# A change to a kernel

A Trainium2 kernel in raw Bass. Each change is traced through the code before it is run; then its result is given, and at the end why.

## The inputs

From the reference program:

~~~python
D_MODEL = 1024
BATCH = 1
SEQ = 256
DEPTH = 2
CHUNK = 64
Q_BLOCK = 128
CONV_WIDTH = 1024
CONV_GROUPS = 16
CONV_K = 3
MLA_HEADS = 16
QK_NOPE = 64
QK_ROPE = 32
V_DIM = 64
Q_LORA = 256
KV_LORA = 128
ROPE_THETA = 10000.0
N_BRANCH = 2
D_FF_DENSE = 2816
N_EXPERTS = 8
TOP_K = 2
D_FF_EXPERT = 1792
N_DENSE = (DEPTH + 1) // 2
N_MOE = DEPTH // 2
EPS = 1e-6
IN_SIZES = (CONV_WIDTH, CONV_WIDTH, CONV_WIDTH, Q_LORA, KV_LORA + QK_ROPE, N_BRANCH * D_MODEL)
IN_COLS = sum(IN_SIZES)
kernel_name = "hybrid_shortconv_mla_moe_trunk"
_drawn_inputs = setup_inputs
def setup_inputs(seed: int = 0) -> dict:
    key = jax.random.key(seed)
    ks = jax.random.split(key, 32)
    def nrm(k, shape, fan_in):
        return jax.random.normal(k, shape, jnp.float32) * (fan_in ** -0.5)
    def gain(k, shape):
        return 1.0 + 0.05 * jax.random.normal(k, shape, jnp.float32)
    x = jax.random.normal(ks[0], (BATCH, SEQ, D_MODEL), jnp.float32)
    offset = jax.random.randint(ks[1], (BATCH,), 0, 64, dtype=jnp.int32) * CHUNK
    positions = offset[:, None] + jnp.arange(SEQ, dtype=jnp.int32)[None, :]
    H = MLA_HEADS
    return {
        "x": x,
        "positions": positions,
        "norm_mix": gain(ks[2], (DEPTH, D_MODEL)),
        "w_in": nrm(ks[3], (DEPTH, D_MODEL, IN_COLS), D_MODEL),
        "b_gate": 0.02 * jax.random.normal(ks[4], (DEPTH, N_BRANCH * D_MODEL), jnp.float32),
        "conv_w": nrm(ks[5], (DEPTH, CONV_K, 1, CONV_WIDTH), CONV_K),
        "w_conv_out": nrm(ks[6], (DEPTH, CONV_WIDTH, D_MODEL), CONV_WIDTH),
        "norm_q": gain(ks[7], (DEPTH, Q_LORA)),
        "norm_kv": gain(ks[8], (DEPTH, KV_LORA)),
        "w_uq": nrm(ks[9], (DEPTH, Q_LORA, H * (QK_NOPE + QK_ROPE)), Q_LORA),
        "w_ukv": nrm(ks[10], (DEPTH, KV_LORA, H * (QK_NOPE + V_DIM)), KV_LORA),
        "w_attn_out": nrm(ks[11], (DEPTH, H * V_DIM, D_MODEL), H * V_DIM),
        "w_mix_out": nrm(ks[12], (DEPTH, D_MODEL, D_MODEL), D_MODEL),
        "norm_ffn": gain(ks[13], (DEPTH, D_MODEL)),
        "dense_w_gate": nrm(ks[14], (N_DENSE, D_MODEL, D_FF_DENSE), D_MODEL),
        "dense_w_up": nrm(ks[15], (N_DENSE, D_MODEL, D_FF_DENSE), D_MODEL),
        "dense_w_down": nrm(ks[16], (N_DENSE, D_FF_DENSE, D_MODEL), D_FF_DENSE),
        "router_w": nrm(ks[17], (N_MOE, D_MODEL, N_EXPERTS), D_MODEL),
        "moe_w_gate": nrm(ks[18], (N_MOE, N_EXPERTS, D_MODEL, D_FF_EXPERT), D_MODEL),
        "moe_w_up": nrm(ks[19], (N_MOE, N_EXPERTS, D_MODEL, D_FF_EXPERT), D_MODEL),
        "moe_w_down": nrm(ks[20], (N_MOE, N_EXPERTS, D_FF_EXPERT, D_MODEL), D_FF_EXPERT),
        "norm_final": gain(ks[21], (D_MODEL,)),
    }
def setup_inputs(seed=0):
    import zlib
    import numpy as np
    out = dict(_drawn_inputs(seed))
    spreads = {}
    factors = {'norm_q': 2.828, 'norm_kv': 3.466}
    for name, (base, spread) in spreads.items():
        noise = np.random.default_rng([zlib.crc32(name.encode()), seed]).standard_normal(out[name].shape)
        drawn = base * np.exp(spread * noise) if base else spread * noise
        out[name] = __import__('jax').numpy.asarray(drawn.astype(out[name].dtype))
    for name, factor in factors.items():
        out[name] = (out[name] * factor).astype(out[name].dtype)
    return out
~~~

## The kernel

This version passes the check below. Parts that the changes do not touch are left out, as marked.

~~~python
from contextlib import ExitStack
import concourse.bass as bass
import numpy as np
from concourse import mybir
F32 = mybir.dt.float32
F32R = mybir.dt.float32r
I32 = mybir.dt.int32
U32 = mybir.dt.uint32
ACT = mybir.ActivationFunctionType
ALU = mybir.AluOpType
AX = mybir.AxisListType.X
ds = bass.ds
P = 128
D = 1024
KC = D // P
S = 256
NT = S // P
DEPTH = 2
CHUNK = 64
CONV_K = 3
HEADS, NOPE, ROPE, VD = 16, 64, 32, 64
QK = NOPE + ROPE
RH = ROPE // 2
Q_LORA, KV_LORA = 256, 128
LAT = Q_LORA + KV_LORA + ROPE
LC = (Q_LORA + KV_LORA) // P
F_DENSE, F_EXPERT, EXPERTS = 2816, 1792, 8
EPS = 1e-6
THETA = 10000.0
SCALE = float(QK) ** -0.5
MASKED = -1e30
NB = 512
HB = 256
HC = HB // P
SLOT = 2048
G_CHUNKS = ((0, 3), (3, 3), (6, 2))
COL_B, COL_C, COL_U, COL_LAT, COL_G = 0, D, 2 * D, 3 * D, 3 * D + LAT
BLK_LAT, BLK_CU, BLK_B, BLK_GATE0, BLK_UQ, BLK_UKV, BLK_CONV, BLK_GATE, BLK_ATT, BLK_MIX, MIXER = (
    0, 1, 5, 7, 8, 9, 10, 12, 15, 17, 19)
DENSE = F_DENSE // HB
MIX = (0, MIXER + DENSE)
FFN = (MIXER, 2 * MIXER + DENSE)
SLAB_SIZES = tuple(n * NB for _, n in G_CHUNKS)
LAT_SIZES = tuple(n * LAT for _, n in G_CHUNKS)
UQ_SIZES = (2 * NB,) * 3
UKV_SIZES = (2 * NB, NB, NB)
FFN_SIZES = (SLOT,) * 3
def mixer_sizes(b):
    return {BLK_LAT: LAT_SIZES, BLK_UQ: UQ_SIZES, BLK_UKV: UKV_SIZES, MIXER: FFN_SIZES}.get(b, SLAB_SIZES)
def raw_value(block, j, first):
    if j == 2:
        return 16 * (block + 1)
    doubled = {MIX[0]: 0, FFN[0]: 0, MIX[1]: DENSE, FFN[1]: DENSE}[first]
    return 16 * (first + doubled) + (32 if first in FFN else 16) * (block - first + 1)
GRANULE_AHEAD = {6 * g + s: (BLK_GATE + g + 1, j) for g in range(3) for s, j in ((2, 0), (4, 1), (6, 2))}
PAIR_CU, PAIR_B, PAIR_GATE0, PAIR_UQ, PAIR_UKV, PAIR_CONV, PAIR_GATE, PAIR_ATT, PAIR_MIX, PAIRS = (
    0, 4, 6, 7, 10, 14, 16, 19, 21, 23)
GATE_BLK = (BLK_GATE0, BLK_GATE, BLK_GATE + 1, BLK_GATE + 2)
GATE_PAIR = (PAIR_GATE0, PAIR_GATE, PAIR_GATE + 1, PAIR_GATE + 2)
GATE_SLOTS = 6
HALF = F_EXPERT // 2
HN, HK = HALF // 2, HALF // P
GU_N = 2 * KC
STEPS = 2 * EXPERTS
ROUNDS = 2
RAW_SLOTS, W_SLOTS, SLOT_W = 12, 6, 1024
GRANULES = [(r, k, n) for r in range(ROUNDS) for k in range(STEPS + 1) for n in range(GU_N + HK)
            if (k < STEPS if n < GU_N else k > 0)]
SEQ = {g: i for i, g in enumerate(GRANULES)}
PER_ROUND = len(GRANULES) // ROUNDS
def granule_width(n):
    return HALF if n < GU_N else D
def slot_history(slots):
    return [i - slots if i >= slots else None for i in range(len(GRANULES))]
RAW_BEFORE, W_BEFORE = slot_history(RAW_SLOTS), slot_history(W_SLOTS)
BETWEEN = {}
for k in range(1, STEPS):
    BETWEEN[k, 3], BETWEEN[k, 9] = ("hidden", k - 1, 0), ("hidden", k - 1, 1)
for e in range(EXPERTS - 1):
# ... lines 80 to 89 left out
BETWEEN_ORDER = [BETWEEN[at] for at in sorted(BETWEEN)]
TURN = {what: i for i, what in enumerate(BETWEEN_ORDER)}
def build_trunk(nc, x, positions, norm_mix, w_in, b_gate, conv_w, w_conv_out, norm_q, norm_kv, w_uq, w_ukv,
# ... lines 93 to 95 left out
    with ctx:
        sizeof = 4
        at = [(nc.sbuf_base + 31) // 32 * 32]
        def place(name, shape, dt=F32):
            t = nc.alloc_sbuf_tensor_at(name, shape, dt, offset=at[0])
            at[0] += (int(np.prod(shape[1:])) * sizeof + 31) // 32 * 32
            return t
        def regions(*groups):
            start, end, got = at[0], at[0], []
            for group in groups:
                at[0] = start
                got += [place(*t) for t in group]
                end = max(end, at[0])
            at[0] = end
            return got
        def sem(name):
            return ctx.enter_context(nc.semaphore(name))
# ... lines 113 to 122 left out
        NCOL = DEPTH * (CONV_K * KC + LC)
# ... lines 124 to 162 left out
        raw_slot = raw[:, :, :, :].rearrange("p a j (u n) -> p (a j u) n", n=SLOT_W)
        hi_slot, lo_slot = (b[:, :, :].rearrange("p j (u n) -> p (j u) n", n=SLOT_W) for b in (w_hi, w_lo))
# ... lines 165 to 171 left out
        bank = [ctx.enter_context(nc.psum_tensor(f"bank{i}", [P, NB], F32)) for i in range(8)]
        B_QK, B_S, B_PT, B_O = 4, 5, 6, 7
        B_T = 4
        B_LAT, B_LT = 4, 6
# ... lines 176 to 178 left out
        used = [sem(f"used{j}") for j in range(3)]
# ... lines 180 to 197 left out
        e_raw_in = [sem(f"e_raw_in{s}") for s in range(RAW_SLOTS)]
        e_hi_made, e_lo_made, e_used, e_silu_made, e_hid_made, e_hid_tr, e_hT_hi_made, e_hT_lo_made = (sem(n) for n in (
            "e_hi_made", "e_lo_made", "e_used", "e_silu_made", "e_hid_made", "e_hid_tr", "e_hT_hi_made", "e_hT_lo_made"))
# ... lines 201 to 203 left out
        B_GU, B_HT = 4, 6
        B_X, B_Y, B_GATE, B_UP = (2, 3), (0, 1), (4, 5), (6, 7)
        B_XHI, B_XLO = (4, 5, 6, 7), (2, 3, 0, 1)
        B_BACK = (4, 5, 6, 7)
        OUTS = 1 + PAIRS
        def by_dve(pair, t):
            return pair == PAIR_GATE0 or pair >= PAIR_GATE or (t == 0 and PAIR_UKV <= pair < PAIR_CONV)
        def wait_read(eng, L, pair, t):
            mine = [by_dve(p, t) == by_dve(pair, t) for p in range(PAIRS)]
            eng.wait_ge((dve_out if by_dve(pair, t) else act_out)[t], sum(mine) * L + sum(mine[:pair + 1]))
        def wait_residual(eng, N):
            if N == 0:
                eng.wait_ge(h_in, 16)
            elif N % 2:
                for t in range(NT):
                    wait_read(eng, N // 2, PAIRS - 1, t)
            else:
                eng.wait_ge(h_new, (4, 4 + 4 * EXPERTS)[N // 2 - 1])
        def wait_out(eng, L, pair, t):
            if pair == PAIR_UKV and t == 1:
                pair, t = pair + 1, 0
            if t == 0:
                eng.wait_ge(out_made, OUTS * L + 1 + pair + 1)
            else:
                b, j = ((BLK_CU + pair, 2) if pair < PAIR_UQ else (BLK_UQ, pair - PAIR_UQ) if pair < PAIR_UKV else
                        (BLK_UKV, pair - PAIR_UKV - 1) if pair < PAIR_CONV else (BLK_CONV + pair - PAIR_CONV, 2))
                eng.wait_ge(used[j], MIX[L] + b + 1)
        def wait_pair_free(eng, L, pair, t):
            if pair >= 2:
                wait_read(eng, L, pair - 2, t)
        def raw_of(i):
            return raw_slot[:, (i + RAW_SLOTS // 2) % RAW_SLOTS, 0:granule_width(GRANULES[i][2])]
        def w_of(slots, i):
            return slots[:, i % W_SLOTS, 0:granule_width(GRANULES[i][2])]
        def wait_x_read(eng, r, what):
            kind, n, q = what
            if kind == "hidden":
                eng.wait_ge(e_hT_lo_made, 2 * (STEPS * r + n) + q + 1)
            elif kind == "tokens_hi":
                eng.wait_ge(x_hi_in, 4 * (EXPERTS // 2 * r + n) + q + 1)
            elif kind == "tokens_lo":
                eng.wait_ge(x_lo_in, 4 * (EXPERTS // 2 * r + n) + q + 1)
            elif kind == "sel":
                eng.wait_ge(selT_in, EXPERTS // 2 * r + n + 1)
            else:
                eng.wait_ge(h_new, 4 + 4 * (EXPERTS * r + n) + q + 1)
        def second_round(eng, round_of, after=None):
            eng.wait_ge(flag_made, 1)
            over = eng.value_load(flag[0:1, 0:1], min_val=0, max_val=1)
            with eng.If(over > 0):
                round_of(1)
                if after is not None:
                    after()
        block = ctx.enter_context(nc.Block())
        @block.sync
        def _(sp):
            loaded_reg = sp.alloc_register("loaded")
            def load(b, j, first, parts, settled=False):
                at_span_start = isinstance(b, int) and b == first
                before = {FFN[0]: MIX[0], MIX[1]: FFN[0], FFN[1]: MIX[1]}.get(first) if at_span_start else first
# ... lines 264 to 267 left out
                if settled or b >= 2:
                    sp.wait_ge(lo_made[j], b - 1)
                if settled or b >= 1:
                    sp.wait_ge(raw_in[j], loaded)
                for dst, src in parts:
                    sp.dma_start(dst, src).then_inc(raw_in[j], 16)
            def slot(b, j, n, width):
                return raw[:, b % 2, j, 0:n * width].rearrange("p (c n) -> p c n", n=width)
            def slab(b, first, w, col, width=NB):
                for j, (c0, n) in enumerate(G_CHUNKS):
                    load(b, j, first, [(slot(b, j, n, width), w[:, c0:c0 + n, col:col + width])])
            def chunks(w):
                return w.rearrange("(c p) n -> p c n", p=P)
            def gate_up(b, i, first, w_gate, w_up, settled):
                for j in range(2):
                    dst = raw[:, b % 2, j, :].rearrange("p (c w n) -> p c w n", w=2, n=HB)
                    load(b, j, first, [(dst[:, :, n, :], w[:, 4 * j:4 * j + 4, ds(i * HB, HB)])
                                       for n, w in enumerate((w_gate, w_up))], settled)
            def down(b, i, first, w_down):
                load(b, 2, first, [(slot(b, 2, HC, D), w_down[:, ds(i * HC, HC), :])], True)
            def ffn(F, first, n, w_gate, w_up, w_down):
                gate_up(F, 0, first, w_gate, w_up, True)
                with sp.Fori(1, n) as i:
                    gate_up(F + i, i, first, w_gate, w_up, True)
                    down(F + i - 1, i - 1, first, w_down)
                down(F + n - 1, n - 1, first, w_down)
            sp.dma_start(h[:, :, :], x[0].rearrange("(t p) d -> p t d", p=P)).then_inc(h_in, 16)
            for L in range(DEPTH):
                B = MIX[L]
# ... lines 297 to 317 left out
                else:
                    def expert_loads(r):
                        for i in range(PER_ROUND * r, PER_ROUND * (r + 1)):
                            _, k, n = GRANULES[i]
                            if RAW_BEFORE[i] is None:
                                s = (i + RAW_SLOTS // 2) % RAW_SLOTS
                                sp.wait_ge(lo_made[s % 6 // 2], MIX[1] + (BLK_MIX, BLK_MIX + 1)[s < RAW_SLOTS // 2] + 1)
                            else:
                                sp.wait_ge(e_lo_made, RAW_BEFORE[i] + 1)
                            if n < GU_N:
                                w, c, col = (moe_w_gate, moe_w_up)[n // KC][0], n % KC, k % 2 * HALF
                                src = w[k // 2, c * P:(c + 1) * P, col:col + HALF]
                            else:
                                row = ((k - 1) % 2 * HK + n - GU_N) * P
                                src = moe_w_down[0][(k - 1) // 2, row:row + P, :]
                            sp.dma_start(raw_of(i), src).then_inc(e_raw_in[i % RAW_SLOTS], 16)
                    expert_loads(0)
                    second_round(sp, expert_loads)
            for t in range(NT):
                sp.wait_ge(xs_made, 4 * NT + t + 1)
                sp.dma_start(out[0, t * P:(t + 1) * P, :], xs[:, t, :]).then_inc(stored, 16)
            sp.wait_ge(stored, 16 * NT)
        @block.gpsimd
        def _(pool):
            links = [0]
            def link(ins):
                links[0] += 1
                ins.then_inc(pool_link, 1)
                pool.wait_ge(pool_link, links[0])
# ... lines 347 to 362 left out
            def norm_root(N, next_gain):
                pool.wait_ge(sq_act, N + 1)
                pool.wait_ge(sq_dve, N + 1)
                link(pool.tensor_scalar(var, sq_sum, 1.0 / D, EPS, ALU.mult, ALU.add))
                pool.tensor_tensor(rstd, var, minus_half[:, 0:2], ALU.pow).then_inc(rstd_made, 1)
                if next_gain is not None:
                    pool.wait_ge(xs_made, 2 * N + 2)
                    pool.dma_start(gain[:, :], next_gain.partition_broadcast(P)).then_inc(gain_in, 16)
# ... lines 371 to 402 left out
        def _(act):
            def hi(b, j, n, first, settled=False):
                act.wait_ge(raw_in[j], raw_value(b, j, first))
                if settled or b >= 1:
                    act.wait_ge(used[j], b)
                act.activation(w_hi[:, j, 0:n], raw[:, b % 2, j, 0:n], ACT.Copy).then_inc(hi_made[j], 1)
            def his(L, b):
                first = MIX[L] if b < MIXER else FFN[L]
                for j in range(3 if b < MIXER else 2):
                    hi(MIX[L] + b, j, mixer_sizes(b)[j], first)
            def square_tile(N):
                wait_residual(act, N)
                act.activation(xs[:, 0, :], h[:, 0, :], ACT.Square, accum_out=sq_sum[:, 0:1]).then_inc(sq_act, 1)
            def transposed_hi(use, dst, banks=range(4)):
                for n in banks:
                    act.wait_ge(tr_made, 4 * use + n + 1)
                    act.activation(dst[:, 2 * n:2 * n + 2, :], bank[B_T + n][:, :].rearrange("p (c s) -> p c s", s=S),
                                   ACT.Copy).then_inc(tr_hi, 1)
            def out_copy(L, pair, dst):
                for t in range(NT):
                    wait_out(act, L, pair, t)
                    act.activation(dst(t), bank[2 * (pair % 2) + t][:, :], ACT.Copy).then_inc(act_out[t], 1)
            def mixer(L):
                B = MIX[L]
# ... lines 427 to 491 left out
                for n in range(HEADS + 3):
                    if n < HEADS:
                        act.wait_ge(qk_tr, HEADS * L + n + 1)
                        if n:
                            act.wait_ge(s_made, HEADS * L + n)
                        act.activation(qkT[0:QK, :], bank[B_QK][0:QK, :], ACT.Copy).then_inc(qk_in, 1)
                    if 1 <= n <= HEADS:
                        act.wait_ge(max_made, 2 * (HEADS * L + n))
# ... lines 500 to 506 left out
                    if 2 <= n <= HEADS + 1:
                        act.wait_ge(p_tr, HEADS * L + n - 1)
                        if n >= 3:
                            act.wait_ge(o_made, HEADS * L + n - 2)
                        act.activation(pT[:, :], bank[B_PT][:, 0:3 * P], ACT.Copy).then_inc(p_in, 1)
                    if n == HEADS + 2:
                        transposed_hi(4 * L + 1, aT_hi, (0, 1))
# ... lines 514 to 524 left out
                    hi(B + BLK_MIX, j, SLAB_SIZES[j], B)
                transposed_hi(4 * L + 2, bT_hi, (2, 3))
                his(L, BLK_MIX + 1)
                if L == 0:
                    his(L, MIXER)
                else:
                    for i in range(W_SLOTS):
                        expert_hi(i)
            def expert_hi(i):
                act.wait_ge(e_raw_in[i % RAW_SLOTS], 16 * (i // RAW_SLOTS + 1))
                if W_BEFORE[i] is None:
                    act.wait_ge(used[i // 2], MIX[1] + BLK_MIX + 2)
                else:
                    act.wait_ge(e_used, W_BEFORE[i] + 1)
                act.activation(w_of(hi_slot, i), raw_of(i), ACT.Copy).then_inc(e_hi_made, 1)
            def silu(F, fb):
                for t in range(NT):
                    act.wait_ge((gu_made, used[1])[t], (fb + 1, F + 1)[t])
                    act.activation(sg[:, t, :], bank[B_GU + t][:, 0:HB], ACT.Silu).then_inc(silu_made, 1)
            def hidden_hi(fb):
                act.wait_ge(hid_tr, fb + 1)
                act.activation(hT_hi[:, :, :], bank[B_HT][:, :].rearrange("p (c s) -> p c s", s=S), ACT.Copy).then_inc(hT_hi_made, 1)
            def ffn_step(F, fb, first, ahead):
                hi(F - 1, 2, SLOT, first, True)
                hidden_hi(fb - 1)
                if ahead:
                    hi(F + 1, 0, SLOT, first, True)
                    silu(F, fb)
                    hi(F + 1, 1, SLOT, first, True)
            mixer(0)
            act.wait_ge(router_in, 16)
            act.activation(rw_hi[:, :], rwt[:, :], ACT.Copy).then_inc(rw_hi_made, 1)
            square_tile(1)
            transposed_hi(3, aT_hi)
            F = FFN[0]
# ... lines 560 to 573 left out
            for t in range(NT):
                act.activation(xn_hi[:, t, :], xs[:, t, :], ACT.Copy).then_inc(xn_hi_made, 1)
            act.wait_ge(lmax_made, 1)
            act.activation(rt[:, :, 5, 0:1], rt[:, :, 4, 0:1], ACT.Exp).then_inc(lexp_made, 1)
            def pair_hi(r, p, q, b):
                act.wait_ge(x_hi_tr, 4 * (EXPERTS // 2 * r + p) + q + 1)
                act.activation(x_hiT[p % 2][:, 2 * q:2 * q + 2, :], bank[b][:, :].rearrange("p (c s) -> p c s", s=S),
                               ACT.Copy).then_inc(x_hi_in, 1)
            def pair_lo(r, p, q, b):
                act.wait_ge(x_lo_tr, 4 * (EXPERTS // 2 * r + p) + q + 1)
                act.activation(x_loT[p % 2][:, 2 * q:2 * q + 2, :], bank[b][:, :].rearrange("p (c s) -> p c s", s=S),
                               ACT.Copy).then_inc(x_lo_in, 1)
            def sel_transposed(r, p, b):
                act.wait_ge(selT_tr, EXPERTS // 2 * r + p + 1)
                act.activation(selT[:, p % 2, :, :], bank[b][:, :].rearrange("p (x s) -> p x s", s=S), ACT.Copy).then_inc(selT_in, 1)
            def expert_silu(r, k):
                act.wait_ge(e_used, SEQ[r, k, KC - 1] + 1)
                if r or k:
                    act.wait_ge(e_hid_made, 2 * (STEPS * r + k))
                for u in range(2):
                    act.activation(sg_buf[:, u * HN:(u + 1) * HN], bank[B_GATE[u]][:, 0:HN], ACT.Silu).then_inc(e_silu_made, 1)
            def hidden_hi_half(r, k, q, b):
                act.wait_ge(e_hid_tr, 2 * (STEPS * r + k) + q + 1)
                c0, c1 = ((0, 4), (4, HK))[q]
                act.activation(hT_hi_buf[:, c0 * P:c1 * P], bank[b][:, 0:(c1 - c0) * P], ACT.Copy).then_inc(e_hT_hi_made, 1)
            def output_hi(r, e):
                act.wait_ge(e_used, SEQ[r, 2 * e + 2, GU_N + HK - 1] + 1)
                for u in range(2):
                    act.activation(y_hi[:, u * NB:(u + 1) * NB], bank[B_Y[u]][:, :], ACT.Copy).then_inc(y_hi_made, 1)
            def experts(r):
                for q, b in enumerate(B_XHI):
                    pair_hi(r, 0, q, b)
                if r:
                    for i in range(PER_ROUND, PER_ROUND + W_SLOTS):
                        expert_hi(i)
                def between(k, n):
                    if (k, n) in BETWEEN:
                        what = BETWEEN[k, n]
                        kind, m, q = what
                        b = B_X[TURN[what] % 2]
                        if kind == "hidden":
                            hidden_hi_half(r, m, q, b)
                        elif kind == "tokens_hi":
                            pair_hi(r, m, q, b)
                        elif kind == "tokens_lo":
                            pair_lo(r, m, q, b)
                        elif kind == "sel":
                            sel_transposed(r, m, b)
                for i in range(PER_ROUND * r, PER_ROUND * (r + 1)):
                    _, k, n = GRANULES[i]
                    if i + W_SLOTS < PER_ROUND * (r + 1):
                        expert_hi(i + W_SLOTS)
                    if n == KC:
                        expert_silu(r, k)
                    between(k, n)
                    if n == GU_N + HK - 1 and k % 2 == 0:
                        output_hi(r, k // 2 - 1)
            experts(0)
# ... lines 632 to 634 left out
        def _(dve):
            links = [0]
            def link(*ins):
                for i in ins:
                    links[0] += 1
                    i.then_inc(dve_link, 1)
                dve.wait_ge(dve_link, links[0])
            def lo(b, j, n):
                dve.wait_ge(hi_made[j], b + 1)
                dve.tensor_tensor(w_lo[:, j, 0:n], raw[:, b % 2, j, 0:n], w_hi[:, j, 0:n].bitcast(F32),
                                  ALU.subtract).then_inc(lo_made[j], 1)
            def los(L, b):
                for j in range(3 if b < MIXER else 2):
                    lo(MIX[L] + b, j, mixer_sizes(b)[j])
            def square_tile(N):
                wait_residual(dve, N)
                dve.tensor_tensor_reduce(out=xs[:, 1, :], in0=h[:, 1, :], in1=h[:, 1, :], scale=1.0, scalar=0.0,
                                         op0=ALU.mult, op1=ALU.add, accum_out=sq_sum[:, 1:2]).then_inc(sq_dve, 1)
            def scale_tokens(N):
                dve.wait_ge(rstd_made, N + 1)
                dve.wait_ge(gain_in, 16 * (N + 1))
                for t in range(NT):
                    dve.scalar_tensor_tensor(out=xs[:, t, :], in0=h[:, t, :], scalar=rstd[:, t:t + 1], in1=gain[:, :],
                                             op0=ALU.mult, op1=ALU.mult).then_inc(xs_made, 1)
            def transposed_lo(use, dst, dst_hi, banks=range(4)):
                for n in banks:
                    dve.wait_ge(tr_hi, 4 * use + n + 1)
                    dve.tensor_tensor(dst[:, 2 * n:2 * n + 2, :], bank[B_T + n][:, :].rearrange("p (c s) -> p c s", s=S),
                                      dst_hi[:, 2 * n:2 * n + 2, :].bitcast(F32), ALU.subtract).then_inc(tr_lo, 1)
            def heads_of(t, d):
                return t.rearrange("p (h d) -> p h d", d=d)
# ... lines 666 to 686 left out
            def channel_constants():
                dve.wait_ge(cols_tr, 1)
                dve.tensor_copy(cols[:, :], bank[7][:, 0:NCOL]).then_inc(cols_made, 1)
            def mixer(L):
                B = MIX[L]
                def add_bias(g):
                    for t in range(NT):
                        wait_out(dve, L, GATE_PAIR[g], t)
                        part = gates[:, t, g * NB:(g + 1) * NB]
                        dve.tensor_tensor(part, part, bank[2 * (GATE_PAIR[g] % 2) + t][:, :], ALU.add).then_inc(dve_out[t], 1)
# ... lines 697 to 820 left out
                for u in range(2):
# ... lines 822 to 824 left out
                        dve.tensor_tensor(part, part, bank[2 * ((PAIR_MIX + u) % 2) + t][:, :], ALU.add).then_inc(dve_out[t], 1)
                    if u == 0:
                        if L == 0:
                            lo(B + MIXER, 0, SLOT)
                        else:
                            expert_lo(0)
                            expert_lo(1)
            def expert_lo(i):
                dve.wait_ge(e_hi_made, i + 1)
                dve.tensor_tensor(w_of(lo_slot, i), raw_of(i), w_of(hi_slot, i).bitcast(F32), ALU.subtract).then_inc(e_lo_made, 1)
            def hidden(fb):
                for t in range(NT):
                    dve.wait_ge(silu_made, 2 * fb + t + 1)
                    dve.tensor_tensor(hid[:, t, :], sg[:, t, :], bank[B_GU + t][:, HB:2 * HB], ALU.mult).then_inc(hid_made, 1)
            def hidden_lo(fb):
                dve.wait_ge(hT_hi_made, fb + 1)
                dve.tensor_tensor(hT_lo[:, :, :], bank[B_HT][:, :].rearrange("p (c s) -> p c s", s=S),
                                  hT_hi[:, :, :].bitcast(F32), ALU.subtract).then_inc(hT_lo_made, 1)
            def ffn_step(F, fb, ahead):
                lo(F - 1, 2, SLOT)
                hidden_lo(fb - 1)
                if ahead:
                    lo(F + 1, 0, SLOT)
                    hidden(fb)
                    lo(F + 1, 1, SLOT)
            mixer(0)
            dve.wait_ge(rw_hi_made, 1)
            dve.tensor_tensor(rw_lo[:, :], rwt[:, :], rw_hi[:, :].bitcast(F32), ALU.subtract).then_inc(rw_lo_made, 1)
            square_tile(1)
            scale_tokens(1)
            transposed_lo(3, aT_lo, aT_hi)
            F = FFN[0]
# ... lines 857 to 868 left out
            for t in range(NT):
                dve.wait_ge((down_made, used[2])[t], (1, F + DENSE)[t])
                for u in range(2):
                    part = h[:, t, u * NB:(u + 1) * NB]
                    dve.tensor_tensor(part, part, bank[2 * t + u][:, :], ALU.add).then_inc(h_new, 1)
            mixer(1)
            square_tile(3)
            expert_lo(2)
            scale_tokens(3)
            expert_lo(3)
            transposed_lo(7, aT_lo, aT_hi)
            lg, mx, ix, ixf, df, w1, w2, pick = (rt[:, :, n, :] for n in range(8))
            iota_e, chose1, chose2 = (rt[:, :, n, :] for n in (8, 9, 10))
            for i in range(4, W_SLOTS):
                expert_lo(i)
            dve.wait_ge(logitsT_made, 1)
            dve.tensor_copy(hid[0:EXPERTS, 0, :], bank[2][0:EXPERTS, 0:S]).then_inc(logitsT_in, 1)
            dve.wait_ge(logits_made, 1)
            link(*[dve.tensor_copy(lg[:, t, :], bank[t][:, 0:EXPERTS]) for t in range(NT)])
            link(*[dve.memset(iota_e[:, :, n:n + 1], float(n)) for n in range(EXPERTS)])
            link(*[dve.max(mx[:, t, :], lg[:, t, :]) for t in range(NT)])
            link(*[dve.max_index(ix[:, t, :].bitcast(U32), mx[:, t, :], lg[:, t, :]) for t in range(NT)])
            link(dve.tensor_copy(ixf, ix.bitcast(U32)))
            dve.tensor_tensor(df[:, :, 0:1], mx[:, :, 1:2], mx[:, :, 0:1], ALU.subtract).then_inc(lmax_made, 1)
            for t in range(NT):
                dve.tensor_scalar(chose1[:, t, :], iota_e[:, t, :], ixf[:, t, 0:1], None, ALU.is_equal).then_inc(dve_link, 1)
                dve.tensor_scalar(chose2[:, t, :], iota_e[:, t, :], ixf[:, t, 1:2], None, ALU.is_equal).then_inc(dve_link, 1)
            links[0] += 2 * NT
            dve.wait_ge(dve_link, links[0])
# ... lines 898 to 913 left out
            def choose(r, p):
                for x in range(2):
                    for t in range(NT):
                        dve.tensor_scalar(sel[:, t, x * P:(x + 1) * P], slot_no[:, r * P:(r + 1) * P],
                                          token_slot[:, t, 2 * p + x:2 * p + x + 1], None, ALU.is_equal).then_inc(sel_made, 1)
            def split_tokens():
                for t in range(NT):
                    dve.wait_ge(xn_hi_made, t + 1)
                    dve.tensor_tensor(xn_lo[:, t, :], xs[:, t, :], xn_hi[:, t, :].bitcast(F32), ALU.subtract).then_inc(xn_lo_made, 1)
            def count_overflow():
                link(dve.reduce_max(small[:, 40:41], counts[:, :], AX))
                link(dve.tensor_scalar(small[:, 41:42], small[:, 40:41], float(P), None, ALU.is_gt))
                dve.tensor_copy(flag[:, :], small[:, 41:42]).then_inc(flag_made, 1)
            def output_lo(E):
                for u in range(2):
                    dve.wait_ge(y_hi_made, 2 * E + u + 1)
                    dve.tensor_tensor(y_lo[:, u * NB:(u + 1) * NB], bank[B_Y[u]][:, :], y_hi[:, u * NB:(u + 1) * NB].bitcast(F32),
                                      ALU.subtract).then_inc(y_lo_made, 1)
            def add_output(E, e, q, b):
                dve.wait_ge(back_made, 4 * E + q + 1)
                part = h[:, q // 2, q % 2 * NB:(q % 2 + 1) * NB]
                dve.scalar_tensor_tensor(out=part, in0=bank[b][:, :], scalar=expert_gate[:, q // 2, e:e + 1],
                                         in1=part, op0=ALU.mult, op1=ALU.add).then_inc(h_new, 1)
            def expert_hidden(r, k):
                for u in range(2):
                    part = slice(u * HN, (u + 1) * HN)
                    dve.wait_ge(e_silu_made, 2 * (STEPS * r + k) + u + 1)
                    dve.tensor_tensor(hid_buf[:, part], sg_buf[:, part], bank[B_UP[u]][:, 0:HN], ALU.mult).then_inc(e_hid_made, 1)
            def hidden_lo_half(r, k, q, b):
                dve.wait_ge(e_hT_hi_made, 2 * (STEPS * r + k) + q + 1)
                c0, c1 = ((0, 4), (4, HK))[q]
                dve.tensor_tensor(hT_lo_buf[:, c0 * P:c1 * P], bank[b][:, 0:(c1 - c0) * P],
                                  hT_hi_buf[:, c0 * P:c1 * P].bitcast(F32), ALU.subtract).then_inc(e_hT_lo_made, 1)
            def experts(r):
                if r == 0:
# ... lines 949 to 952 left out
                for q, b in enumerate(B_XLO):
                    dve.wait_ge(x_lo_tr, 4 * (EXPERTS // 2 * r) + q + 1)
                    dve.tensor_copy(x_loT[0][:, 2 * q:2 * q + 2, :], bank[b][:, :].rearrange("p (c s) -> p c s", s=S)).then_inc(x_lo_in, 1)
                if r == 0:
                    count_overflow()
                else:
                    for i in range(PER_ROUND, PER_ROUND + W_SLOTS):
                        expert_lo(i)
                def between(k, n):
                    if (k, n) in BETWEEN:
                        what = BETWEEN[k, n]
                        kind, m, q = what
                        b = B_X[TURN[what] % 2]
                        if kind == "hidden":
                            hidden_lo_half(r, m, q, b)
                        elif kind == "back":
                            add_output(EXPERTS * r + m, m, q, b)
                    if k % 4 == 1 and n == 4 and k < STEPS - 4:
                        dve.wait_ge(selT_tr, EXPERTS // 2 * r + k // 4 + 1)
                        choose(r, k // 4 + 1)
                for i in range(PER_ROUND * r, PER_ROUND * (r + 1)):
                    _, k, n = GRANULES[i]
                    if i + W_SLOTS < PER_ROUND * (r + 1):
                        expert_lo(i + W_SLOTS)
                    if n == GU_N - 1:
                        expert_hidden(r, k)
                    between(k, n)
                    if n == GU_N + HK - 1 and k % 2 == 0:
                        output_lo(EXPERTS * r + k // 2 - 1)
                for q, b in enumerate(B_BACK):
# ... lines 983 to 988 left out
        def _(pe):
            def product(dst, x_hi, x_lo, b_hi, b_lo, start, stop):
                pe.matmul(dst, x_hi, b_hi, start=start, stop=False)
                pe.matmul(dst, x_hi, b_lo, start=False, stop=False)
                return pe.matmul(dst, x_lo, b_hi, start=False, stop=stop)
            def tile(m, c, t):
                return m[:, c, t * P:(t + 1) * P]
            def w(j, c, n, width, m):
                return m[:, j, c * width:c * width + n]
            def slab(L, b, pair, x_hi, x_lo, use=None, after_granule_0=None):
                for j, (c0, nc_) in enumerate(G_CHUNKS):
                    if use is not None:
                        pe.wait_ge(tr_lo, 4 * use + (c0 + nc_ + 1) // 2)
                    pe.wait_ge(lo_made[j], MIX[L] + b + 1)
                    for t in range(NT):
                        if j == 0:
# ... lines 1005 to 1009 left out
                        if j == 2 and t == 0:
                            last.then_inc(out_made, 1)
                    last.then_inc(used[j], 1)
                    if j == 0 and after_granule_0 is not None:
                        after_granule_0()
            def transpose_tokens(src, use, halves=(0, 1)):
                for u in halves:
                    for n in (2 * u, 2 * u + 1):
                        for c in (2 * n, 2 * n + 1):
                            for t in range(NT):
                                last = pe.transpose(bank[B_T + n][:, (c % 2) * S + t * P:(c % 2) * S + (t + 1) * P],
                                                    src(t)[:, c * P:(c + 1) * P], ident[:, :])
                        last.then_inc(use, 1)
            def transpose_normed(N):
                for t in range(NT):
                    pe.wait_ge(xs_made, NT * N + t + 1)
                    for n in range(4):
                        for c in (2 * n, 2 * n + 1):
                            last = pe.transpose(bank[B_T + n][:, (c % 2) * S + t * P:(c % 2) * S + (t + 1) * P],
                                                xs[:, t, c * P:(c + 1) * P], ident[:, :])
                        if t == NT - 1:
                            last.then_inc(tr_made, 1)
# ... lines 1032 to 1063 left out
                def transpose_b():
                    for t in range(NT):
                        wait_read(pe, L, PAIR_B + 1, t)
                    pe.wait_ge(z_in, 4 * (L + 1))
                    transpose_tokens(lambda t: proj[:, 2, t, :], b_tr)
# ... lines 1069 to 1150 left out
                def half(src, u, sem_ready, value):
                    def transposes():
                        pe.wait_ge(sem_ready, value)
                        transpose_tokens(src, tr_made, (u,))
                    return transposes
# ... lines 1156 to 1159 left out
            def gate_up(F, fb, j):
                pe.wait_ge(lo_made[j], F + 1)
                for t in range(NT):
                    if j == 0 and not (isinstance(fb, int) and fb == 0):
                        pe.wait_ge(hid_made, 2 * fb - 1 + t)
                    for c in range(4):
                        last = product(bank[B_GU + t][:, :], tile(aT_hi, 4 * j + c, t), tile(aT_lo, 4 * j + c, t),
                                       w(j, c, NB, NB, w_hi), w(j, c, NB, NB, w_lo), j == 0 and c == 0, j == 1 and c == 3)
                    if j == 1 and t == 0:
                        last.then_inc(gu_made, 1)
                last.then_inc(used[j], 1)
            def hidden_transposes(fb):
                pe.wait_ge(hid_made, 2 * fb + 2)
                for c in range(HC):
                    for t in range(NT):
                        last = pe.transpose(bank[B_HT][:, c * S + t * P:c * S + (t + 1) * P], hid[:, t, c * P:(c + 1) * P], ident[:, :])
                last.then_inc(hid_tr, 1)
            def down(F, fb, start, stop):
                pe.wait_ge(hT_lo_made, fb + 1)
                pe.wait_ge(lo_made[2], F + 1)
                for t in range(NT):
                    for u in range(2):
                        for c in range(HC):
                            last = product(bank[2 * t + u][:, :], tile(hT_hi, c, t), tile(hT_lo, c, t),
                                           w_hi[:, 2, c * D + u * NB:c * D + (u + 1) * NB], w_lo[:, 2, c * D + u * NB:c * D + (u + 1) * NB],
                                           start and c == 0, stop and c == HC - 1)
                    if stop and t == 0:
                        last.then_inc(down_made, 1)
                last.then_inc(used[2], 1)
            def ffn_step(F, fb, start):
                gate_up(F, fb, 0)
                hidden_transposes(fb - 1)
                gate_up(F, fb, 1)
                down(F - 1, fb - 1, start, False)
            pe.wait_ge(ident_made, 1)
            mixer(0)
            F = FFN[0]
# ... lines 1197 to 1227 left out
            last.then_inc(ranks_made, 1)
            def gather(r, p, q, b, src, made):
                for c in range(2):
                    for t in range(NT):
                        last = pe.matmul(bank[b][:, c * S:(c + 1) * S], src[:, t, (2 * q + c) * P:(2 * q + c + 1) * P],
                                         sel[:, t, :], start=t == 0, stop=t == 1)
                last.then_inc(made, 1)
            def transpose_sel(b):
                for x in range(2):
                    for t in range(NT):
                        last = pe.transpose(bank[b][:, x * S + t * P:x * S + (t + 1) * P], sel[:, t, x * P:(x + 1) * P].bitcast(F32),
                                            ident[:, :])
                last.then_inc(selT_tr, 1)
            def bring_back(r, e, q, b):
                t, u = q // 2, q % 2
                pe.wait_ge(selT_in, EXPERTS // 2 * r + e // 2 + 1)
                pe.wait_ge(y_lo_made, 2 * (EXPERTS * r + e) + 2)
                tokens = selT[:, e // 2 % 2, e % 2, t * P:(t + 1) * P]
                pe.matmul(bank[b][:, :], tokens, y_hi[:, u * NB:(u + 1) * NB], start=True, stop=False)
                pe.matmul(bank[b][:, :], tokens, y_lo[:, u * NB:(u + 1) * NB], start=False, stop=True).then_inc(back_made, 1)
            def hidden_half_transposes(r, k, q, b):
                pe.wait_ge(e_hid_made, 2 * (STEPS * r + k) + 2)
                for n, c in enumerate(range(4) if q == 0 else range(4, HK)):
                    last = pe.transpose(bank[b][:, n * P:(n + 1) * P], hid_buf[:, c * P:(c + 1) * P], ident[:, :])
                last.then_inc(e_hid_tr, 1)
            def gate_up_granule(r, k, n):
# ... lines 1254 to 1257 left out
                    if k % 4 == 0:
                        pe.wait_ge(x_hi_in, 4 * (EXPERTS // 2 * r + p) + 4)
                    if r or k:
                        pe.wait_ge(e_silu_made, 2 * (STEPS * r + k))
                if n == KC and (r or k):
                    pe.wait_ge(e_hid_made, 2 * (STEPS * r + k))
                pe.wait_ge(e_lo_made, i + 1)
                for u in range(2):
                    part = slice(u * HN, (u + 1) * HN)
                    last = product(bank[(B_GATE, B_UP)[n // KC][u]][:, 0:HN], tile(x_hiT[p % 2], c, x), tile(x_loT[p % 2], c, x),
                                   w_of(hi_slot, i)[:, part], w_of(lo_slot, i)[:, part], c == 0, c == KC - 1)
                last.then_inc(e_used, 1)
            def down_granule(r, k, n):
                i, c, half = SEQ[r, k, n], n - GU_N, (k - 1) % 2
                if c == 0 and half == 0 and (r or k > 1):
                    pe.wait_ge(y_lo_made, 2 * (EXPERTS * r + (k - 1) // 2))
                if c in (0, 4):
                    pe.wait_ge(e_hT_lo_made, 2 * (STEPS * r + k - 1) + c // 4 + 1)
                pe.wait_ge(e_lo_made, i + 1)
                part = slice(c * P, (c + 1) * P)
                for u in range(2):
                    cols_u = slice(u * NB, (u + 1) * NB)
                    last = product(bank[B_Y[u]][:, :], hT_hi_buf[:, part], hT_lo_buf[:, part], w_of(hi_slot, i)[:, cols_u],
                                   w_of(lo_slot, i)[:, cols_u], half == 0 and c == 0, half == 1 and c == HK - 1)
                last.then_inc(e_used, 1)
            def experts(r):
                pe.wait_ge(sel_made, 2 * EXPERTS * r + 4)
# ... lines 1285 to 1292 left out
                def between(k, n):
                    if (k, n) in BETWEEN:
                        what = BETWEEN[k, n]
                        kind, m, q = what
                        turn = TURN[what]
                        b = B_X[turn % 2]
                        if turn >= 2:
                            wait_x_read(pe, r, BETWEEN_ORDER[turn - 2])
                        else:
                            pe.wait_ge(x_lo_in, 4 * (EXPERTS // 2 * r) + 2)
                        if kind == "hidden":
                            hidden_half_transposes(r, m, q, b)
                        elif kind == "tokens_hi":
                            pe.wait_ge(sel_made, 2 * EXPERTS * r + 4 * m + 4)
                            gather(r, m, q, b, xn_hi, x_hi_tr)
                        elif kind == "tokens_lo":
                            gather(r, m, q, b, xn_lo, x_lo_tr)
                        elif kind == "sel":
                            transpose_sel(b)
                        else:
                            bring_back(r, m, q, b)
# ... lines 1314 to 1325 left out
_INS = ["x", "positions", "norm_mix", "w_in", "b_gate", "conv_w", "w_conv_out", "norm_q", "norm_kv", "w_uq", "w_ukv",
        "w_attn_out", "w_mix_out", "norm_ffn", "dense_w_gate", "dense_w_up", "dense_w_down", "router_w",
        "moe_w_gate", "moe_w_up", "moe_w_down", "norm_final"]
def kernel(**inputs):
# ... lines 1330 to 1335 left out
    for name in _INS:
        a = _np.ascontiguousarray(inputs[name])
        arrays[f"in_{name}"] = a
        args.append(nc.dram_tensor(f"in_{name}", a.shape, _mybir.dt.from_np(a.dtype), kind="ExternalInput").ap())
    args.append(nc.dram_tensor("out_0", (1, S, D), F32, kind="ExternalOutput").ap())
# ... lines 1341 to 1344 left out
~~~

## The check

Each version is built for the chip and then run in the instruction-level simulator with its race detector on. The run must end, and the outputs must be finite and agree with the reference within bounds. A version can fail by a data race, a semaphore race, a deadlock, NaN or inf, wrong values, a read of memory that it has not written, or a refusal by the build. The simulator fills memory that was never written with NaN and refuses most reads of bytes that still belong to an earlier tile.

## Change 1, to the kernel above

~~~diff
--- before.py
+++ after.py
@@ -70,6 +70,10 @@
 PER_ROUND = len(GRANULES) // ROUNDS
 def granule_width(n):
     return HALF if n < GU_N else D
+SPLITS = []
+for i in range(0, len(GRANULES), 2):
+    SPLITS += [(i, 2)] if granule_width(GRANULES[i][2]) == granule_width(GRANULES[i + 1][2]) else [(i, 1), (i + 1, 1)]
+SPLIT_OF = {i + x: m for m, (i, n) in enumerate(SPLITS) for x in range(n)}
 def slot_history(slots):
     return [i - slots if i >= slots else None for i in range(len(GRANULES))]
 RAW_BEFORE, W_BEFORE = slot_history(RAW_SLOTS), slot_history(W_SLOTS)
@@ -231,8 +235,12 @@
         def wait_pair_free(eng, L, pair, t):
             if pair >= 2:
                 wait_read(eng, L, pair - 2, t)
-        def raw_of(i):
-            return raw_slot[:, (i + RAW_SLOTS // 2) % RAW_SLOTS, 0:granule_width(GRANULES[i][2])]
+        def raw_of(i, n=1):
+            at_slot = (i + RAW_SLOTS // 2) % RAW_SLOTS
+            return raw_slot[:, at_slot:at_slot + n, 0:granule_width(GRANULES[i][2])]
+        def split_of(slots, m):
+            i, n = SPLITS[m]
+            return slots[:, i % W_SLOTS:i % W_SLOTS + n, 0:granule_width(GRANULES[i][2])]
         def w_of(slots, i):
             return slots[:, i % W_SLOTS, 0:granule_width(GRANULES[i][2])]
         def wait_x_read(eng, r, what):
@@ -323,14 +331,14 @@
                                 s = (i + RAW_SLOTS // 2) % RAW_SLOTS
                                 sp.wait_ge(lo_made[s % 6 // 2], MIX[1] + (BLK_MIX, BLK_MIX + 1)[s < RAW_SLOTS // 2] + 1)
                             else:
-                                sp.wait_ge(e_lo_made, RAW_BEFORE[i] + 1)
+                                sp.wait_ge(e_lo_made, SPLIT_OF[RAW_BEFORE[i]] + 1)
                             if n < GU_N:
                                 w, c, col = (moe_w_gate, moe_w_up)[n // KC][0], n % KC, k % 2 * HALF
                                 src = w[k // 2, c * P:(c + 1) * P, col:col + HALF]
                             else:
                                 row = ((k - 1) % 2 * HK + n - GU_N) * P
                                 src = moe_w_down[0][(k - 1) // 2, row:row + P, :]
-                            sp.dma_start(raw_of(i), src).then_inc(e_raw_in[i % RAW_SLOTS], 16)
+                            sp.dma_start(raw_of(i)[:, 0, :], src).then_inc(e_raw_in[i % RAW_SLOTS], 16)
                     expert_loads(0)
                     second_round(sp, expert_loads)
             for t in range(NT):
@@ -528,15 +536,18 @@
                 if L == 0:
                     his(L, MIXER)
                 else:
-                    for i in range(W_SLOTS):
+                    for i in range(0, W_SLOTS, 2):
                         expert_hi(i)
-            def expert_hi(i):
-                act.wait_ge(e_raw_in[i % RAW_SLOTS], 16 * (i // RAW_SLOTS + 1))
-                if W_BEFORE[i] is None:
-                    act.wait_ge(used[i // 2], MIX[1] + BLK_MIX + 2)
-                else:
-                    act.wait_ge(e_used, W_BEFORE[i] + 1)
-                act.activation(w_of(hi_slot, i), raw_of(i), ACT.Copy).then_inc(e_hi_made, 1)
+            def expert_hi(first):
+                for m in sorted({SPLIT_OF[first], SPLIT_OF[first + 1]}):
+                    i, n = SPLITS[m]
+                    for x in range(i, i + n):
+                        act.wait_ge(e_raw_in[x % RAW_SLOTS], 16 * (x // RAW_SLOTS + 1))
+                    if W_BEFORE[i] is None:
+                        act.wait_ge(used[i // 2], MIX[1] + BLK_MIX + 2)
+                    else:
+                        act.wait_ge(e_used, W_BEFORE[i + n - 1] + 1)
+                    act.activation(split_of(hi_slot, m), raw_of(i, n), ACT.Copy).then_inc(e_hi_made, 1)
             def silu(F, fb):
                 for t in range(NT):
                     act.wait_ge((gu_made, used[1])[t], (fb + 1, F + 1)[t])
@@ -604,7 +615,7 @@
                 for q, b in enumerate(B_XHI):
                     pair_hi(r, 0, q, b)
                 if r:
-                    for i in range(PER_ROUND, PER_ROUND + W_SLOTS):
+                    for i in range(PER_ROUND, PER_ROUND + W_SLOTS, 2):
                         expert_hi(i)
                 def between(k, n):
                     if (k, n) in BETWEEN:
@@ -621,8 +632,8 @@
                             sel_transposed(r, m, b)
                 for i in range(PER_ROUND * r, PER_ROUND * (r + 1)):
                     _, k, n = GRANULES[i]
-                    if i + W_SLOTS < PER_ROUND * (r + 1):
-                        expert_hi(i + W_SLOTS)
+                    if i % 2 and i + W_SLOTS < PER_ROUND * (r + 1):
+                        expert_hi(i - 1 + W_SLOTS)
                     if n == KC:
                         expert_silu(r, k)
                     between(k, n)
@@ -828,10 +839,12 @@
                             lo(B + MIXER, 0, SLOT)
                         else:
                             expert_lo(0)
-                            expert_lo(1)
-            def expert_lo(i):
-                dve.wait_ge(e_hi_made, i + 1)
-                dve.tensor_tensor(w_of(lo_slot, i), raw_of(i), w_of(hi_slot, i).bitcast(F32), ALU.subtract).then_inc(e_lo_made, 1)
+            def expert_lo(first):
+                for m in sorted({SPLIT_OF[first], SPLIT_OF[first + 1]}):
+                    i, n = SPLITS[m]
+                    dve.wait_ge(e_hi_made, m + 1)
+                    dve.tensor_tensor(split_of(lo_slot, m), raw_of(i, n), split_of(hi_slot, m).bitcast(F32),
+                                      ALU.subtract).then_inc(e_lo_made, 1)
             def hidden(fb):
                 for t in range(NT):
                     dve.wait_ge(silu_made, 2 * fb + t + 1)
@@ -875,12 +888,10 @@
             square_tile(3)
             expert_lo(2)
             scale_tokens(3)
-            expert_lo(3)
             transposed_lo(7, aT_lo, aT_hi)
             lg, mx, ix, ixf, df, w1, w2, pick = (rt[:, :, n, :] for n in range(8))
             iota_e, chose1, chose2 = (rt[:, :, n, :] for n in (8, 9, 10))
-            for i in range(4, W_SLOTS):
-                expert_lo(i)
+            expert_lo(4)
             dve.wait_ge(logitsT_made, 1)
             dve.tensor_copy(hid[0:EXPERTS, 0, :], bank[2][0:EXPERTS, 0:S]).then_inc(logitsT_in, 1)
             dve.wait_ge(logits_made, 1)
@@ -956,7 +967,7 @@
                 if r == 0:
                     count_overflow()
                 else:
-                    for i in range(PER_ROUND, PER_ROUND + W_SLOTS):
+                    for i in range(PER_ROUND, PER_ROUND + W_SLOTS, 2):
                         expert_lo(i)
                 def between(k, n):
                     if (k, n) in BETWEEN:
@@ -972,8 +983,8 @@
                         choose(r, k // 4 + 1)
                 for i in range(PER_ROUND * r, PER_ROUND * (r + 1)):
                     _, k, n = GRANULES[i]
-                    if i + W_SLOTS < PER_ROUND * (r + 1):
-                        expert_lo(i + W_SLOTS)
+                    if i % 2 and i + W_SLOTS < PER_ROUND * (r + 1):
+                        expert_lo(i - 1 + W_SLOTS)
                     if n == GU_N - 1:
                         expert_hidden(r, k)
                     between(k, n)
@@ -1261,7 +1272,7 @@
                         pe.wait_ge(e_silu_made, 2 * (STEPS * r + k))
                 if n == KC and (r or k):
                     pe.wait_ge(e_hid_made, 2 * (STEPS * r + k))
-                pe.wait_ge(e_lo_made, i + 1)
+                pe.wait_ge(e_lo_made, SPLIT_OF[i] + 1)
                 for u in range(2):
                     part = slice(u * HN, (u + 1) * HN)
                     last = product(bank[(B_GATE, B_UP)[n // KC][u]][:, 0:HN], tile(x_hiT[p % 2], c, x), tile(x_loT[p % 2], c, x),
@@ -1273,7 +1284,7 @@
                     pe.wait_ge(y_lo_made, 2 * (EXPERTS * r + (k - 1) // 2))
                 if c in (0, 4):
                     pe.wait_ge(e_hT_lo_made, 2 * (STEPS * r + k - 1) + c // 4 + 1)
-                pe.wait_ge(e_lo_made, i + 1)
+                pe.wait_ge(e_lo_made, SPLIT_OF[i] + 1)
                 part = slice(c * P, (c + 1) * P)
                 for u in range(2):
                     cols_u = slice(u * NB, (u + 1) * NB)
~~~

### Trace

1. Diff, in order.
 - Module level: adds `SPLITS` (a pair, or two singles where widths differ) and `SPLIT_OF` (granule to split index).
 - `raw_of(i, n=1)` becomes 3-D. `split_of(slots, m)` is added over `hi_slot`/`lo_slot`.
 - SP: the raw refill wait on `e_lo_made` is counted in splits. The DMA destination is `raw_of(i)[:, 0, :]`.
 - ACT: `expert_hi(first)` covers two granules, with one `e_hi_made` per split. Callers step by 2: initial six, round 1 prologue, odd `i` in the loop.
 - DVE: `expert_lo(first)` does likewise with `e_lo_made`. The early calls become 0, 2, 4.
 - PE: both granule functions wait on `e_lo_made >= SPLIT_OF[i] + 1`.

2. Enumeration. HALF=896, HK=7, GU_N=16. k=0 gives 16 granules, k=1..15 give 23 each (345), k=16 gives 7. PER_ROUND=368 and the total is 736, so `GRANULES[i + 1]` stays in range. Trips:
 - (0,1): widths 896/896, one split, m=0.
 - (38,39): 38 is k=1, n=22 (1024) and 39 is k=2, n=0 (896), so two singles.
 - (54,55): n=15 then n=16, two singles.
 - (60,61): n=21, 22, a pair.
 - (360,361): k=15 n=22 and k=16 n=16, both 1024, a pair.
 - (366,367) ends round 0, and 368 starts round 1 on an even index. No split spans rounds.

3. Can a pair wrap around the slots? Raw slot (i+6)%12 for even i is even, at most 10, so `at_slot:at_slot+2` ends at 12 at most. W slot i%6 is 0, 2 or 4, ending at 6 at most. i=0: raw 6,7 and W 0,1. i=60: raw 6,7 and W 0,1. i=366: 372%12=0, raw 0,1; 366%6=0, W 0,1. The slots match `w_of(hi_slot, i)` on PE for i and i+1, with `SLOT_W`=1024 between them and equal widths. The bytes PE reads are those written.

4. Operand legality. ACT writes `w_hi` as [128, 2, 896] or [128, 2, 1024] from raw of equal shape, in SBUF. Dim 0 is partitions and later steps stay inside a row, as the Trainium skill's SBUF page requires. DVE `tensor_tensor` gets three operands of one shape, all starting at partition 0; `.bitcast(F32)` keeps element size. The DMA destination after `[:, 0, :]` is [128, width], matching `src`. No buffer grows.

5. ACT waits. For a pair, `e_raw_in[x % 12]` is awaited for both x at 16*(x//12+1). For (12,13): semaphores 0 and 1 at 32. `e_used` waits `W_BEFORE[i + n - 1] + 1`; for (6,7) that is 2, so PE finished granules 0 and 1, the users of W slots 0,1. For single 38 it is 33, for 39 it is 34. For the first six, `used[i//2]` with i=0,2,4 gives 0,1,2, and slots (0,1),(2,3),(4,5) lie in j=0,1,2. Both members of each pair formerly waited on that same semaphore. Every hi write follows the last reader.

6. DVE and its counts. Does split m always see the right increment? ACT visits `sorted({...})` in rising m: (0,2,4), then at odd i first=i+5. i=1 gives 6, i=33 gives first 38 (both singles), i=361 gives 366; i=363 fails 369<368. Round 1: prologue 368, 370, 372, then i=369 gives 374. All splits appear once, in order, so `e_hi_made` m+1 means split m. DVE makes the same sequence, so `e_lo_made` likewise. The lo write inherits the PE release through the hi wait, and reads raw before its own increment.

7. SP refill. Granule 12 waits `e_lo_made >= SPLIT_OF[0]+1` = 1, after both ACT and DVE read raw 6,7. Granule 13 waits 1 too. Granule 50 waits on `SPLIT_OF[38]+1`, 38 being alone, and 51 on the next. The next increment on an `e_raw_in` semaphore follows a lo that followed the ACT wait on the previous value, so no foreign increment meets a wait.

8. Does preparation start too late? Formerly at iteration i granule i+6 was converted after `e_used >= i+1`. Now at odd i the pair (i+5, i+6) is converted with wait (i+6-6)+1 = i+1: the same wait at the same place. Only granule i+5 moves, from iteration i-1 to i. PE granule i+5 therefore also needs ACT/DVE tasks of iteration i-1: `expert_silu`, `between`, `expert_hidden`. The printed ones wait for PE granules or interludes at or before their own position. Example n==KC at i=8, k=0: the silu waits `e_used >= 8`, while granule 14 comes later. The wait closes.

9. One DVE task has its own position: `choose` at k%4==1, n==4 waits `selT_tr`. For k=1 that is i=20, even; lo is now issued through 25 rather than 26. It would stall only if the "sel" interlude sat beyond granule 25, n=9. The "sel" entries of BETWEEN are in lines left out, so their position is not printed. A selT transpose must precede `choose`, which overwrites `sel`; nothing printed places it that late. This is left as a small residue.

10. Early DVE calls. `expert_lo(0)` sits between u=0 and u=1 of the last projection. It needs ACT hi(0,1), which needs raw 0 and 1 and `used[0]` at MIX[1]+19. Raw 0,1 wait `lo_made[0] >= 48`, satisfied by block 47's conversion. `used[0]` is PE's granule 0 of the final block, before DVE's u=1 add is needed. Formerly `expert_lo(1)` stood here with the same needs. `expert_lo(2)` before `scale_tokens(3)` adds granule 3: raw 3 waits `lo_made[1]`, and hi waits `used[1]`, as granule 2 does. DVE has already run `square_tile(3)`, so Pool's `rstd_made` is not starved. ACT's six conversions wait on no e_lo event. `expert_lo(4)` covers 4 and 5.

11. Round 1. ACT `expert_hi(368)` waits `e_used >= 364`, which round 0 reaches (368). SP's refill of 368 waits for the split of 356, completed in round 0. If the round is skipped, nothing waits on its counts.

12. PE waits. Granule 39 waits for its own split, granule 37 for the pair (36,37). `e_used` still rises once per granule, so `expert_silu` and `output_hi` keep granule counts correctly. In the printed code every wait on `e_hi_made` or `e_lo_made` was converted. Parts of `experts`, `gate_up_granule` and `mixer` are left out; nothing is guessed there.

13. Weighing. Values, bytes and arithmetic are unchanged; only grouping differs. The riskiest new access is the paired hi write over two W slots, closed by `act.wait_ge(e_used, W_BEFORE[i + n - 1] + 1)`. The remaining doubt is an unseen interlude position or unseen wait. The forecast is that the version will pass.

Verdict before the run: it passes the check (chance of passing: 90 in 100).

### Result

The version failed with a data race.

~~~text
PsumBankConflict: PSUM bank conflict (core 0): DVE READ(bank6) and the earlier PE WRITE(bank6) both use PSUM bank 6, partitions 0-31, and nothing orders them: the earlier instruction is PE instruction #3605 and engine DVE is only synchronized with PE instructions through #3602.
Prior Instruction I-11308 :  PE Matmult out=[dt.float32@bank6_set:[[512, 128], [1, 448]]] in=[dt.float32r@w_hi_50_set:[[6144, 128], [1, 448]], dt.float32r@aT_lo_54_set+1920:[[2048, 128], [1, 128]]] start_tensor_calc=False stop_tensor_calc=True tile_size=(128, 128) tile_position=(0, 0) 
Current Instruction I-6470 : DVE TensorTensor wait:S[e_silu_made]>=5 out=[dt.float32@hid_buf_82_set:[[896, 128], [1, 448]]] in=[dt.float32@sg_buf_81_set:[[896, 128], [1, 448]], dt.float32@bank6_set:[[512, 128], [1, 448]]] op=AluOpType.mult  update:S[e_hid_made]++1
~~~

## Trying a fix

The message puts DVE's read of bank 6, the step 2 multiply of `expert_hidden` (`e_silu_made>=5`), against PE instruction #3605, an up matmul closing its group; DVE is ordered only through PE's #3602. The silu wait covers gate granule n=7. The up banks were covered only indirectly: `expert_lo(i + W_SLOTS)` at n=15 followed ACT's wait `e_used >= i+1`. For k=2 that granule is 39+15=54, even. The new line `if i % 2 and i + W_SLOTS < PER_ROUND * (r + 1):` in DVE's loop skips it, and the pair issued at i=53 proves only `e_used >= 54`, granules through 53. A repair must make both up reads wait for granule n=15. A wait in `expert_hidden` does so at any parity and keeps the pairing. The printed `expert_silu` and `output_hi` already wait on `e_used` explicitly.

~~~diff
--- before.py
+++ after.py
@@ -947,4 +947,5 @@
                                          in1=part, op0=ALU.mult, op1=ALU.add).then_inc(h_new, 1)
             def expert_hidden(r, k):
+                dve.wait_ge(e_used, SEQ[r, k, GU_N - 1] + 1)
                 for u in range(2):
                     part = slice(u * HN, (u + 1) * HN)
~~~

For k=2 the new wait is `e_used >= 55`, reached only after PE's writes to banks 6 and 7 in granule 54. PE increments `e_used` in order, so later increments follow the counted ones. The low parts that granule 54 needs are issued at earlier DVE iterations, and the unchanged version already required this count there through ACT, so no new cycle is expected. A left-out task may have leaned on the same indirect order; that doubt is small. Chance of passing: 90 in 100.

The patched version passed the check.

The run confirms that one wait in `expert_hidden` closes the race and causes no deadlock; the patched version was not run on a chip. The patch cures the fault, since `e_used` is raised by the granule's own last matmul. Where n=15 falls on an odd index it repeats an order already there. At even indices it restores the order that the unchanged kernel had there: both up reads follow the whole granule, so the read of bank 6 also waits for PE's writes to bank 7. The pairing stays whole. The printed code shows no other place to mend.

## Why change 1 failed

The deciding rule is in the Trainium skill's PSUM page: accesses by two engines to one bank and quadrant must be ordered. Before the change, the conversion call stood ahead of `expert_hidden` in every iteration that holds an up granule, and its `e_hi_made` wait passed on ACT's wait for PE. A chip could be harmed, by an incomplete sum or `PSUM_COLLISION` with wrong data.

The trace in hindsight. Step 8 went wrong. Its "the same wait at the same place" is true for odd `i`, where it was stated, but it did not ask what even `i` lost, and it then said the printed tasks "wait for PE granules or interludes at or before their own position". It looked for waits that had become too late and never for protection that had gone. Its example was `expert_silu` at i=8, which has its own `e_used` wait; `expert_hidden` was named but its lines were not opened.

Step 2's own enumeration lists (54,55) as n=15 then n=16, an even index, so the gap was computable.

Step 12 checked the counts of `e_used`, but not who relied on them indirectly. Step 13 therefore named the wrong riskiest access. Its "only grouping differs" is false too, since at even indices DVE's read of the up banks lost its order after PE's writes. The doubt in step 9 about `choose` was not what the message reports; the patched version leaves those lines as they are and passes.

To carry over. When waits are removed, moved or grouped to run less often, list for each later read or write that they ordered, directly or through another engine, what orders it now. Where the grouping goes by parity, test an iteration of each parity, including PSUM reads whose own wait names another product.
